# A change to a kernel

A Trainium2 kernel in Tile. Each change is traced through the code before it is run; then its result is given, and at the end why.

## The inputs

From the reference program:

~~~python
D_MODEL = 2048
BATCH = 1
SEQ = 256
DEPTH = 2
CHUNK = 64
N_GROUPS = 4
W_G = D_MODEL // N_GROUPS
D_MIX = N_GROUPS * W_G
GMLP_BLOCK = 128
GMLP_HEADS = 4
GMLP_HEAD_DIM = W_G // GMLP_HEADS
MLA_NOPE = 128
MLA_ROPE = 64
MLA_V = 128
MLA_HEADS = W_G // MLA_V
Q_LORA = 3 * D_MODEL // 16
KV_LORA = D_MODEL // 8
ROPE_THETA = 10000.0
Q_BLOCK = 128
SCONV_K = 3
CONF_K = 31
D_FF = 11 * D_MODEL // 4
FFN_K = 3
LN_EPS = 1e-5
RMS_EPS = 1e-6
ALPHA = (2.0 * DEPTH) ** 0.25
BETA = (8.0 * DEPTH) ** -0.25
IN_WIDTHS = (2 * W_G, Q_LORA, KV_LORA, MLA_ROPE, W_G, W_G, W_G, 2 * W_G)
IN_COLS = sum(IN_WIDTHS)
IN_SPLITS = tuple(sum(IN_WIDTHS[:i + 1]) for i in range(len(IN_WIDTHS) - 1))
kernel_name = "hybrid_headgroup_streaming_encoder"
_drawn_inputs = setup_inputs
def setup_inputs(seed: int = 0) -> dict:
    key = jax.random.key(seed)
    ks = jax.random.split(key, 32)
    L = DEPTH
    def nrm(k, shape, scale):
        return jax.random.normal(k, shape, jnp.float32) * scale
    return {
        "x": nrm(ks[0], (BATCH, SEQ, D_MODEL), 1.0),
        "c": nrm(ks[1], (BATCH, D_MODEL), 1.0),
        "w_mod": nrm(ks[2], (L, D_MODEL, 6 * D_MODEL), 0.5 * D_MODEL ** -0.5),
        "b_mod": nrm(ks[3], (L, 6 * D_MODEL), 0.01),
        "w_in": nrm(ks[4], (L, D_MODEL, IN_COLS), D_MODEL ** -0.5),
        "gmlp_ln_g": 1.0 + nrm(ks[5], (L, W_G), 0.02),
        "gmlp_ln_b": nrm(ks[6], (L, W_G), 0.02),
        "gmlp_w_s": nrm(ks[7], (L, GMLP_HEADS, GMLP_BLOCK, GMLP_BLOCK), GMLP_BLOCK ** -0.5),
        "gmlp_b_s": nrm(ks[8], (L, GMLP_HEADS, GMLP_BLOCK), 0.02),
        "mla_q_norm": 1.0 + nrm(ks[9], (L, Q_LORA), 0.02),
        "mla_w_uq": nrm(ks[10], (L, Q_LORA, MLA_HEADS * (MLA_NOPE + MLA_ROPE)), Q_LORA ** -0.5),
        "mla_kv_norm": 1.0 + nrm(ks[11], (L, KV_LORA), 0.02),
        "mla_w_ukv": nrm(ks[12], (L, KV_LORA, MLA_HEADS * (MLA_NOPE + MLA_V)), KV_LORA ** -0.5),
        "sconv_w": nrm(ks[13], (L, SCONV_K, W_G), SCONV_K ** -0.5),
        "conf_w_dw": nrm(ks[14], (L, CONF_K, W_G), CONF_K ** -0.5),
        "conf_b_dw": nrm(ks[15], (L, W_G), 0.02),
        "conf_ln_g": 1.0 + nrm(ks[16], (L, W_G), 0.02),
        "conf_ln_b": nrm(ks[17], (L, W_G), 0.02),
        "w_out": nrm(ks[18], (L, D_MIX, D_MODEL), BETA * D_MIX ** -0.5),
        "post_mix_g": 1.0 + nrm(ks[19], (L, D_MODEL), 0.02),
        "post_mix_b": nrm(ks[20], (L, D_MODEL), 0.02),
        "ffn_w_up": nrm(ks[21], (L, D_MODEL, 2 * D_FF), D_MODEL ** -0.5),
        "ffn_w_conv": nrm(ks[22], (L, FFN_K, D_FF), FFN_K ** -0.5),
        "ffn_b_conv": nrm(ks[23], (L, D_FF), 0.02),
        "ffn_w_down": nrm(ks[24], (L, D_FF, D_MODEL), BETA * D_FF ** -0.5),
        "post_ffn_g": 1.0 + nrm(ks[25], (L, D_MODEL), 0.02),
        "post_ffn_b": nrm(ks[26], (L, D_MODEL), 0.02),
    }
def setup_inputs(seed=0):
    import zlib
    import numpy as np
    out = dict(_drawn_inputs(seed))
    spreads = {}
    factors = {'b_mod': 4.303,
     'gmlp_ln_g': 8.0,
     'gmlp_ln_b': 8.0,
     'gmlp_b_s': 8.0,
     'mla_q_norm': 8.0,
     'mla_kv_norm': 8.0,
     'conf_b_dw': 8.0,
     'conf_ln_g': 8.0,
     'conf_ln_b': 8.0,
     'ffn_b_conv': 7.922}
    for name, (base, spread) in spreads.items():
        noise = np.random.default_rng([zlib.crc32(name.encode()), seed]).standard_normal(out[name].shape)
        drawn = base * np.exp(spread * noise) if base else spread * noise
        out[name] = __import__('jax').numpy.asarray(drawn.astype(out[name].dtype))
    for name, factor in factors.items():
        out[name] = (out[name] * factor).astype(out[name].dtype)
    return out
~~~

## The kernel

This version passes the check below. Parts that the changes do not touch are left out, as marked.

~~~python
from contextlib import ExitStack
import concourse.bass as bass
import concourse.tile as tile
from concourse import mybir
from concourse._compat import with_exitstack
F32 = mybir.dt.float32
F32R = mybir.dt.float32r
AF = mybir.ActivationFunctionType
ALU = mybir.AluOpType
AX = mybir.AxisListType
P = 128
D = 2048
S = 256
DEPTH = 2
W_G = 512
KT = D // P
D_FF = 5632
NF = D_FF // P
Q_LORA = 384
KV_LORA = 256
HEADS = 4
IN_COLS = 4288
C_UV, C_Q, C_SB, C_SC, C_AG = 0, 1024, 1728, 2240, 3264
ALPHA = (2.0 * DEPTH) ** 0.25
LN_EPS = 1e-5
RMS_EPS = 1e-6
ATT_SCALE = 192.0 ** -0.5
# ... lines 28 to 39 stand in the diff
MODS_AHEAD = 3
BATCHES = ((0, 4), (4, 4), (8, 4), (12, 4))
FEED_US, BLOCK_US, LEAD_US = 2.7, 0.432, 6.0
UQ_ORDER = [h * 192 + c for h in range(4) for c in range(128)] + [h * 192 + 128 + c for h in range(4) for c in range(64)]
PARAMS = 16 + 2 * (96 + 153 + 176)
class Packed:
    def __init__(self, nc, name, size):
        self.flat = nc.dram_tensor(f"in_{name}_dram", (size,), F32, kind="ExternalInput").ap()
        self.size, self.at, self.plan = size, 0, []
    def take(self, width, cut):
        at = self.at
        self.at += P * width
        assert self.at <= self.size
        self.plan.append((at, width, cut))
        return self.flat[at : at + P * width].rearrange("(p c) -> p c", p=P)
    def array(self, a):
        import numpy as np
        assert self.at == self.size == a.size
        flat = np.empty(self.size, np.float32)
        for at, width, cut in self.plan:
            flat[at : at + P * width] = cut(a).reshape(-1)
        return flat
def rows_of(l, k0, nk, c0, width):
    return lambda a: a[l, k0 * P : (k0 + nk) * P, c0 : c0 + width].reshape(nk, P, width).transpose(1, 0, 2)
@with_exitstack
def encoder_kernel(ctx: ExitStack, tc: tile.TileContext, A: dict, consts: bass.AP, out: bass.AP):
    nc = tc.nc
    pe, act, dve, pool = nc.tensor, nc.scalar, nc.vector, nc.gpsimd
    keep = ctx.enter_context(tc.tile_pool(name="keep", bufs=1))
    rawp = ctx.enter_context(tc.tile_pool(name="rawp", bufs=4))
    splitp = ctx.enter_context(tc.tile_pool(name="splitp", bufs=4))
    tmpp = ctx.enter_context(tc.tile_pool(name="tmpp", bufs=4))
    actp = ctx.enter_context(tc.tile_pool(name="actp", bufs=10))
    slotp = ctx.enter_context(tc.tile_pool(name="slotp", bufs=11))
    smallp = ctx.enter_context(tc.tile_pool(name="smallp", bufs=2))
    accp = ctx.enter_context(tc.tile_pool(name="accp", bufs=6, space=bass.MemoryType.PSUM))
    gatep = ctx.enter_context(tc.tile_pool(name="gatep", bufs=2))
# ... lines 77 to 88 left out
    def ident_act(o, i, scale, bias):
        return act.activation(out=o, in_=i, func=AF.Identity, scale=scale, bias=bias)
    def slot(name, dtype=F32):
        return slotp.tile([P, 1024], dtype, tag="slot", name=name)
    cst = keep.tile([P, 1024], F32, name="cst")
# ... lines 94 to 122 left out
        ps = acc_tile("ps_c")
        mm(ps, ones[0:1, :], crow[0:1, i * 512 : (i + 1) * 512], True, True)
        act.activation(out=crep[:, i * 512 : (i + 1) * 512], in_=ps, func=AF.Silu)
    at = [16 + l * 425 for l in range(DEPTH)]
    bcol = [par[:, at[l] : at[l] + 96] for l in range(DEPTH)]
    PM = [par[:, at[l] + 96 : at[l] + 249] for l in range(DEPTH)]
    PF = [par[:, at[l] + 249 : at[l] + 425] for l in range(DEPTH)]
    def plus_one(l, *ms):
        for m in ms:
            b = bcol[l][:, m * KT : (m + 1) * KT]
            dve.tensor_scalar(out=b, in0=b, scalar1=1.0, scalar2=None, op0=ALU.add)
    plus_one(0, SCALE_M)
    def rest_of_constants():
        nc.sync.dma_start(out=par[:, 112:PARAMS], in_=A["params"][:, 112:PARAMS])
        nc.sync.dma_start(out=cst[:, 128:1024], in_=consts[:, 128:1024])
        plus_one(0, SCALE_F, GATE_M, GATE_F)
        plus_one(1, SCALE_M, SCALE_F, GATE_M, GATE_F)
# ... lines 140 to 142 left out
    order_dep = mybir.DependencyInfo(mybir.DependencyClass.NoSync, mybir.DependencyReason.DATA)
    def mod_block(l, m, kt, col):
        raw = raw_tile("wmod")
        c0 = m * D + kt * P
        nc.sync.dma_start(out=raw, in_=A["w_mod"].take(D, lambda a: a[l, :, c0 : c0 + P].T))
        i = dve.scalar_tensor_tensor(
            out=raw, in0=raw, scalar=1.0, in1=crep, op0=ALU.mult, op1=ALU.mult, accum_out=col
# ... lines 150 to 154 left out
    GATES = [(l, m) for l in range(DEPTH) for m in (GATE_M, GATE_F)]
    chores = []
    def chore():
        if chores and chores[0]():
            chores.pop(0)
# ... lines 160 to 166 left out
    def column_steps(l, m, k0=0, k1=KT):
        if k0 == 0:
            columns[(l, m)] = [keep.tile([P, KT], F32, name=f"{n}_{l}_{m}") for n in ("sums", "mod")]
        sums, cols = columns[(l, m)]
        for kt in range(k0, k1):
            last_step[0] = mod_block(l, m, kt, sums[:, kt : kt + 1]).ins.name
            if kt == k1 - 1:
                dve.tensor_tensor(
                    out=cols[:, k0:k1], in0=sums[:, k0:k1], in1=bcol[l][:, m * KT + k0 : m * KT + k1], op=ALU.add
                )
                for j in range(k0, k1):
                    MOD[(l, m, j)] = cols[:, j : j + 1]
                if m in (GATE_M, GATE_F) and k1 == KT:
                    chores.extend(gate_rows(l, m, cols))
                if (l, m) == (0, SHIFT_F) and k1 == KT:
# ... lines 182 to 188 stand in the diff
        late["row"] = gatep.tile([P, D], F32, tag="gate", name="late_row")[:, : (KT - LATE) * P]
        pool.dma_start(out=late["row"], in_=line.rearrange("p k -> (p k)").partition_broadcast(P))
# ... lines 191 to 197 stand in the diff
                part = raw[:, h * n : (h + 1) * n]
                dve.scalar_tensor_tensor(
                    out=part, in0=part, scalar=1.0, in1=late["row"], op0=ALU.mult, op1=ALU.mult,
# ... lines 201 to 213 stand in the diff
            rows = keep.tile([KT, P], F32, tag="rows", name=f"rows_{l}_{m}")
            act.copy(rows, ps[0:KT, 0:P])
            nc.scalar.dma_start(out=line, in_=rows)
            return True
        def spread():
            if GATES.index((l, m)) > len(closed) + 1:
                return False
            g = gatep.tile([P, D], F32, tag="gate", name=f"gate_{l}_{m}")
            nc.sync.dma_start(out=g, in_=line.rearrange("k c -> (k c)").partition_broadcast(P))
            GATE[(l, m)] = g
            return True
# ... lines 225 to 231 stand in the diff
    def phase(l, name):
        pace["phase"] = name
        pace["rate"] = RATES[l][name]
    def pump():
        pace["credit"] += pace["rate"]
        while pace["credit"] >= 1.0:
            pace["credit"] -= 1.0
            next(mods, None)
    def need(l, m):
        rows = m in (GATE_M, GATE_F)
        last = LATE - 1 if (l, m) == (0, SHIFT_F) else KT - 1
        while (l, m) not in GATE if rows else (l, m, last) not in MOD:
            if rows and (l, m, KT - 1) in MOD:
                before = len(chores)
                chore()
                assert len(chores) < before
            else:
                assert next(mods, "end") != "end"
    pending = []
    postponed = []
    background = []
    def flush():
        while pending:
            pending.pop(0)()
    def drain_background():
        while background:
            background.pop(0)()
    def stream(load, products, bg=0):
        item = load()
        flush()
        pending.append(lambda: products(item))
# ... lines 263 to 268 stand in the diff
        if n > 0:
            hold[kind][1] = n - 1
            tc.add_manual_dep(i.ins, name, order_dep, reason="the norm is what the next products wait for")
    exact_turn = [0]
    def weights(w, k0, nk, c0, width, exact=False, spare=0):
        w, l = w
        n = nk * width
        if exact:
            parts, per = [], min(nk, max(1, 1024 // width))
            for k in range(0, nk, per):
                if spare:
                    r = slot("wexact")
# ... lines 281 to 285 left out
                nc.sync.dma_start(out=r[:, :m], in_=w.take(m, rows_of(l, k0 + k, per, c0, width)))
                for j in range(per):
                    parts.append((r[:, j * width : (j + 1) * width], None))
            return parts
        raw = raw_tile("wraw")
        nc.sync.dma_start(out=raw[:, :n], in_=w.take(n, rows_of(l, k0, nk, c0, width)))
        per = max(1, 1024 // width)
        parts = []
        for k in range(0, nk, per):
            m = per * width
            if k < spare:
                hi, lo = slot("thi", F32R), slot("tlo", F32R)
            else:
                hi = splitp.tile([P, 1024], F32R, tag="whi", name="whi")
                lo = splitp.tile([P, 1024], F32R, tag="wlo", name="wlo")
            r = raw[:, k * width : k * width + m]
            held(act.copy(hi[:, :m], r), "cast")
            i = dve.tensor_tensor(out=lo[:, :m], in0=r, in1=hi[:, :m].bitcast(F32), op=ALU.subtract)
            held(i, "split")
            for j in range(per):
                parts.append((hi[:, j * width : (j + 1) * width], lo[:, j * width : (j + 1) * width]))
        return parts
    def act_pair(name):
        both = actp.tile([P, 4 * S], F32R, tag="act", name=name).rearrange("p (k h t) -> p k h t", k=2, h=2)
        return [both[:, :, 0, :], both[:, :, 1, :], both]
# ... lines 311 to 319 stand in the diff
        box = {}
        def products(item, u):
            if u == 0:
                box["c"] = [acc_tile(f"{name}_c{i}") for i in range((ncm + 1) // 2)]
                box["t"] = [[acc_tile(f"{name}_t{t}{i}") for i in range(ntm)] for t in range(2)]
                box["h"] = list(hT)
            for part in (range(0, min(4, ncm)), range(4, ncm)):
                for k, (hi, lo) in enumerate(item):
                    kt = u * nk + k
                    st, sp = kt == 0, kt == KT - 1
                    for i in part:
                        o = box["c"][i // 2][:, (i % 2) * S : (i % 2 + 1) * S]
                        off = slice(i * P, (i + 1) * P)
                        first = st and i % 2 == 0
                        if lo is None:
                            mm(o, hi[:, off], hF(kt), first, sp)
                        else:
                            xh, xl = (h[:, kt % 2, :] for h in box["h"][kt // 2][:2])
                            mm(o, hi[:, off], xh, first, False)
                            mm(o, hi[:, off], xl, False, False)
                            mm(o, lo[:, off], xh, False, sp)
            for k, (hi, lo) in enumerate(item):
                kt = u * nk + k
                st, sp = kt == 0, kt == KT - 1
                for i in range(ntm):
                    off = slice(ncm * P + i * 512, ncm * P + (i + 1) * 512)
                    for t in range(2):
                        tok = slice(t * P, (t + 1) * P)
                        o = box["t"][t][i]
                        if lo is None:
                            mm(o, hF(kt)[:, tok], hi[:, off], st, sp)
                        else:
                            xh, xl = (h[:, kt % 2, tok] for h in box["h"][kt // 2][:2])
                            mm(o, xh, hi[:, off], st, False)
                            mm(o, xh, lo[:, off], False, False)
                            mm(o, xl, hi[:, off], False, sp)
        def load(u, spare=spare):
            return weights(w, u * nk, nk, c0, width, hF is not None, spare if u == 0 else 0)
        def end():
            then(box["c"], box["t"])
        return KT // nk, load, products, end, bg
    def group2(w, c0, name, then, bg=0, spare=0, apart=False):
        nk = 4
        box = {}
        def products(item, u):
            if u == 0:
                box["c"] = [acc_tile(f"{name}_c{i}") for i in range(4)]
                box["h"] = list(hT)
            if apart:
                for part in (range(0, 2), range(2, 4)) if u == 0 else (range(0, 4),):
                    for low in (0, 1):
                        for k, w_k in enumerate(item):
                            kt = u * nk + k
                            both = box["h"][kt // 2][2][:, kt % 2, :, :]
                            for i in part:
                                o, a = box["c"][i], w_k[low][:, i * P : (i + 1) * P]
                                if low:
                                    mm(o[:, :S], a, both[:, 0, :], False, kt == KT - 1)
                                else:
                                    mm(o, a, both.rearrange("p h t -> p (h t)"), kt == 0, False)
                return
            for part in (range(0, 2), range(2, 4)):
                for k, (hi, lo) in enumerate(item):
                    kt = u * nk + k
                    both = box["h"][kt // 2][2][:, kt % 2, :, :]
                    for i in part:
                        o = box["c"][i]
                        off = slice(i * P, (i + 1) * P)
                        mm(o, hi[:, off], both.rearrange("p h t -> p (h t)"), kt == 0, False)
                        mm(o[:, :S], lo[:, off], both[:, 0, :], False, kt == KT - 1)
        def load(u):
            return weights(w, u * nk, nk, c0, 512, False, spare if u == 0 else 0)
        return KT // nk, load, products, lambda: then(box["c"]), bg
    def latent_group(w, c0, name, then, hF=None, bg=0):
        nk = 2
        box = {}
        def products(item, u):
            if u == 0:
                box["wide"] = [acc_tile(f"{name}_w{t}")[:, 0:Q_LORA] for t in range(2)]
                box["narrow"] = [acc_tile(f"{name}_n{t}")[:, 0 : 704 - Q_LORA] for t in range(2)]
                box["h"] = list(hT)
            for k, (hi, lo) in enumerate(item):
                kt = u * nk + k
                st, sp = kt == 0, kt == KT - 1
                for t in range(2):
                    tok = slice(t * P, (t + 1) * P)
                    outs = ((box["wide"][t], slice(0, Q_LORA)), (box["narrow"][t], slice(Q_LORA, 704)))
                    if lo is None:
                        for o, c in outs:
                            mm(o, hF(kt)[:, tok], hi[:, c], st, sp)
                        continue
                    xh, xl = (h[:, kt % 2, tok] for h in box["h"][kt // 2][:2])
                    for o, c in outs:
                        mm(o, xh, hi[:, c], st, False)
                    for o, c in outs:
                        mm(o, xh, lo[:, c], False, False)
                    for o, c in outs:
                        mm(o, xl, hi[:, c], False, sp)
        def load(u):
            return weights(w, u * nk, nk, c0, 704, hF is not None)
        return KT // nk, load, products, lambda: then(box["wide"], box["narrow"]), bg
    hN, first = [], []
    def first_group(w, c0, then):
        parts = []
        for u in range(KT // 4):
            parts.extend(p for p, _ in weights(w, 4 * u, 4, c0, 512, True, int(u < 3)))
        def products(t):
            ps = acc_tile(f"first{t}")
            made = []
            for kt in range(KT):
                i = pe.matmul(
                    ps, hN[kt // 4][:, kt % 4, t * P : (t + 1) * P], parts[kt],
                    start=kt == 0, stop=kt == KT - 1, skip_group_check=True,
                )
                made.append(i.ins.name)
            pending.append(lambda: then(t, ps))
            return made
        first.append(products)
        flush()
        for u in range(KT // 4):
            pump()
    def run(g, ahead=0):
        units, load, products, end, bg = g
        loaded = []
        def get(u):
            while len(loaded) < min(u + 1 + (ahead if u > 0 else 0), units):
# ... lines 446 to 452 stand in the diff
    last_norm, last_power = [None, None], [None]
    def rstd_of(stats, name, want_nmr):
        mv = smallp.tile([P, 2], F32, tag="mv", name=f"mv_{name}", bufs=4)
        dve.bn_aggr(out=mv, in_=stats)
        r = smallp.tile([P, 2], F32, tag="rs", name=f"rs_{name}", bufs=4)
        dve.tensor_scalar(out=r[:, 0:1], in0=mv[:, 1:2], scalar1=LN_EPS, scalar2=None, op0=ALU.add)
        last_power[0] = power(r[:, 0:1], r[:, 0:1])
        if want_nmr:
            last_norm[0] = dve.scalar_tensor_tensor(
                out=r[:, 1:2], in0=mv[:, 0:1], scalar=-1.0, in1=r[:, 0:1], op0=ALU.mult, op1=ALU.mult
# ... lines 463 to 467 left out
    def to_hN(t, q, r, l, m_shift, m_scale, after=None):
        xn = tmp_tile("xn")
        i = ident_act(xn, X[t][:, q * 512 : (q + 1) * 512], r[:, 0:1], r[:, 1:2])
        if t == 0 and q >= 2:
            tc.add_manual_dep(i.ins, turned[q - 2], order_dep, reason="the first blocks' products come first")
        ps = ms_tile("ps_xT")
        for j in range(4):
            i = pe.transpose(ps[:, j * P : (j + 1) * P], xn[:, j * P : (j + 1) * P], ident)
            if after is not None:
                tc.add_manual_dep(i.ins, after, order_dep, reason="the other tile's products come first")
        for j in range(4):
            src, dst = ps[:, j * P : (j + 1) * P], hN[q][:, j, t * P : (t + 1) * P]
            sc = MOD[(l, m_scale, 4 * q + j)]
            without = (l, m_shift) == (0, SHIFT_F) and 4 * q + j >= LATE
            sh = None if without else MOD[(l, m_shift, 4 * q + j)]
            if t == 0 or j % 2 == 0:
                if without:
                    last_norm[1] = act.activation(out=dst, in_=src, func=AF.Copy, scale=sc)
                else:
                    last_norm[1] = ident_act(dst, src, sc, sh)
                turned[q] = last_norm[1].ins.name
            elif without:
                last_norm[0] = dve.tensor_scalar(out=dst, in0=src, scalar1=sc, scalar2=None, op0=ALU.mult)
            else:
                last_norm[0] = dve.tensor_scalar(
                    out=dst, in0=src, scalar1=sc, scalar2=sh, op0=ALU.mult, op1=ALU.add
                )
    CHUNKS = ((0, 1024), (1024, 512), (1536, 512))
    def out_proj(l, stage, w, src, order, gate_of, name, post_g, post_b, before, then, plain=0, bg=0):
# ... lines 497 to 499 left out
        def products(t, item, ps, u, nk):
            parts, acts = item
            for k, (hi, lo) in enumerate(parts):
                st = u == 0 and k == 0
                sp = (u + 1) * nk == nkt and k == nk - 1
                n = len(ps[t])
                cols = [slice(i * 512, (i + 1) * 512) for i in range(n)]
                ahi, alo = acts[k]
                ah = ahi[:, t * P : (t + 1) * P]
                if lo is None:
                    for i in range(n):
                        mm(ps[t][i], ah, hi[:, cols[i]], st, sp)
                    continue
                for i in range(n):
                    mm(ps[t][i], ah, hi[:, cols[i]], st, False)
                for i in range(n):
                    mm(ps[t][i], ah, lo[:, cols[i]], False, False)
                al = alo[:, t * P : (t + 1) * P]
                for i in range(n):
                    mm(ps[t][i], al, hi[:, cols[i]], False, sp)
# ... lines 520 to 547 left out
        def norm(t):
            gb = box["gb"]
            mv, r = rstd_of(stats[t], f"{name}p{t}", False)
            if then is not None:
                junk = acc_tile("junk")
                sums = smallp.tile([P, 16], F32, tag="sums", name=f"sums_{name}{t}")
# ... lines 554 to 601 left out
        for c0, width in CHUNKS:
# ... lines 603 to 606 left out
            def load(u, c0=c0, width=width, nk=nk, units=units, last=last):
                item = load_unit(u, c0, width, nk, units, last)
# ... lines 609 to 669 left out
    def mixers(l, w_in, Y, hF=None, first_mod=None, quarter=None):
# ... lines 671 to 713 left out
        def conv_d(glu):
            yd = slot("convD").rearrange("p (j s) -> p j s", j=4)
            def tap(j, k):
                if k == 30:
                    ident_act(yd[:, j, :], glu[:, j, :], CW(30, j), CB(j))
                else:
# ... lines 720 to 727 left out
                    if scales:
                        tc.add_manual_dep(i.ins, scales.pop(), data_dep, reason="the power's operands share a port with this")
            scaled = []
            def taps(k):
# ... lines 732 to 735 left out
                if len(scaled) < 4:
                    scaled.append(actp.tile([P, 1024], F32, tag="act", name="scaled").rearrange("p (j s) -> p j s", j=4))
                t, n = scaled[(29 - k) % 4], S - 30 + k
                for j in range(4):
                    i = act.activation(out=t[:, j, :n], in_=glu[:, j, :n], func=AF.Copy, scale=CW(k, j))
                    if attended:
                        tc.add_manual_dep(i.ins, attended[0], order_dep, reason="the latents come first")
# ... lines 743 to 757 left out
        def norm_d(yd):
            box = {}
            def mean():
                Y["d"] = slot("yd").rearrange("p (j s) -> p j s", j=4)
# ... lines 762 to 764 left out
            def centred():
                for j in range(4):
                    dve.scalar_tensor_tensor(
                        out=yd[:, j, :], in0=box["mean"][:, :S], scalar=-1.0 / W_G, in1=yd[:, j, :],
                        op0=ALU.mult, op1=ALU.add,
# ... lines 770 to 781 left out
            def deviation():
                rd = smallp.tile([P, 4], F32, tag="rd", name="rd")
                dve.tensor_scalar(
                    out=rd[:, 0:2], in0=box["var"][:, 0:2], scalar1=1.0 / W_G, scalar2=LN_EPS, op0=ALU.mult, op1=ALU.add
# ... lines 786 to 788 left out
                for t in range(2):
                    dve.tensor_scalar(
                        out=dg[:, t * P : (t + 1) * P], in0=ident, scalar1=rd[:, 2 + t : 3 + t], scalar2=None, op0=ALU.mult
# ... lines 792 to 796 left out
            def scaled():
                for j in range(4):
                    dve.tensor_tensor(out=yd[:, j, :], in0=yd[:, j, :], in1=box["r"][:, :S], op=ALU.mult)
                for j in range(4):
                    act.activation(out=Y["d"][:, j, :], in_=yd[:, j, :], func=AF.Silu, scale=CG(j), bias=CLB(j))
            return [mean, centred, variance, deviation, spread, scaled]
        def mix_u(cps, _):
            Y["a"] = slot("ya").rearrange("p (j s) -> p j s", j=4)
            for b in range(2):
                act.activation(
                    out=Y["a"][:, 2 * b : 2 * b + 2, :],
                    in_=cps[b].rearrange("p (j s) -> p j s", j=2),
                    func=AF.Gelu_apprx_tanh,
                )
        def joined_u(cps):
            Y["a"] = slot("ya").rearrange("p (j s) -> p j s", j=4)
            for b, t in joined(cps):
                act.activation(out=Y["a"][:, 2 * b : 2 * b + 2, :], in_=t, func=AF.Gelu_apprx_tanh)
# ... lines 815 to 821 stand in the diff
            nc.sync.dma_start(out=ga, in_=A["gmlp"][l])
            wT = ga[:, 0:512].rearrange("p (h i) -> p h i", h=4)
            pool.memset(wT[64:128, :, 0:64], 0.0)
            for t in range(2):
                st = smallp.tile([P, 1, 6], F32, tag="stA", name="stA")
                dve.bn_stats(out=st[:, 0, :], in_=va[:, t, :])
                mv, r = rstd_of(st, f"A{t}", False)
                dve.scalar_tensor_tensor(
                    out=va[:, t, :], in0=va[:, t, :], scalar=mv[:, 0:1], in1=ga[:, 512:1024], op0=ALU.subtract, op1=ALU.mult
                )
                dve.scalar_tensor_tensor(
                    out=va[:, t, :], in0=va[:, t, :], scalar=r[:, 0:1], in1=ga[:, 1024:1536], op0=ALU.mult, op1=ALU.add
                )
            for b in range(2):
# ... lines 836 to 843 left out
                for t in range(2):
                    dve.tensor_tensor(
# ... lines 846 to 848 left out
                        op=ALU.add,
                    )
                dve.tensor_tensor(
# ... lines 852 to 854 left out
                    op=ALU.mult,
                )
        def mix_b(wide, narrow):
            if hF is None:
                wq0, wq1, wkv = raw_tile("wq0"), raw_tile("wq1"), raw_tile("wkv")
                WQ = [wq0[:, 0:768], wq0[:, 768:1536], wq1[:, 0:768]]
                WKV = [wkv[:, 0:1024], wkv[:, 1024:2048]]
            else:
                WQ = [actp.tile([P, 1024], F32, tag="act", name=f"wq{j}")[:, 0:768] for j in range(3)]
                WKV = [actp.tile([P, 1024], F32, tag="act", name=f"wkv{j}") for j in range(2)]
# ... lines 865 to 871 left out
            if hF is not None:
                for _ in range(MODS_AHEAD):
                    next(mods, None)
                stepped.append(last_step[0])
# ... lines 876 to 901 left out
        def attend(WQ, WKV, lat, q01, rr):
            qg = slot("qg")[:, :768].rearrange("p (j s) -> p j s", j=3)
            kvr = slot("kvr")[:, :768].rearrange("p (j s) -> p j s", j=3)
            def behind(i):
                if stepped:
                    tc.add_manual_dep(i.ins, stepped[0], order_dep, reason="these steps' weights land before the latents turn")
# ... lines 908 to 1123 left out
    def by_blocks(l, w_in, hF, first_mod, quarter, mix_d, mix_u, gelu_v, mix_v, mix_b, mix_c, mix_e):
# ... lines 1125 to 1129 left out
        at = {"mods": 0, "dma": 10.0, "dve": 15.0, "pe": 0.0}
# ... lines 1131 to 1154 left out
        def keep_part(g, ps):
            if len(parts[g]) < len(BATCHES) - 1:
                both = actp.tile([P, 1024], F32, tag="act", name=f"part{g}")
                for i in range(2):
                    act.copy(both[:, i * 512 : (i + 1) * 512], ps[i])
                parts[g].append(both)
            else:
                parts[g].append(ps)
        def total(g):
            *sums, ps = parts[g]
            for other in sums[1:]:
                dve.tensor_tensor(out=sums[0], in0=sums[0], in1=other, op=ALU.add)
            halves = [sums[0][:, i * 512 : (i + 1) * 512] for i in range(2)]
            for i in range(2):
                dve.tensor_tensor(out=halves[i], in0=ps[i], in1=halves[i], op=ALU.add)
# ... lines 1170 to 1172 left out
        for k0, nkt in BATCHES:
            accV = [ms_tile(f"V{l}_{t}") for t in range(2)]
# ... lines 1175 to 1184 left out
            keep_part("V", accV)
            if k0 + nkt == KT:
                mix_d(accD, None)
                mix_u(accU, None)
                for t, v in enumerate(total("V")):
                    gelu_v(t, v)
            es = []
            for kt in range(k0, k0 + nkt, 2):
                es.extend(load(kt, 2, C_SB, 512))
            accE = [ms_tile(f"E{l}_{i}") for i in range(2)]
            for kt, w in enumerate(es, k0):
                channels(accE, kt, w, kt == k0, kt == k0 + nkt - 1)
            keep_part("E", accE)
        sumE = total("E")
        postponed.append(mix_v)
        phase(l, "B")
        run(latent_group(w_in, C_Q, f"B{l}", mix_b, hF=hf, bg=STEPS[l]["B"]))
        phase(l, "C")
        def mix_ce(cps, tps):
            mix_c(cps, tps)
            mix_e(sumE, None)
        run(group(w_in, C_SC, 1024, f"C{l}", mix_ce, hF=hf, bg=STEPS[l]["C"]), 2)
    def ffn_up(l, G):
        pf = PF[l]
        w = (A["ffn_w_up"], l)
# ... lines 1210 to 1216 stand in the diff
                    t = tmp_tile("second").rearrange("p (j s) -> p j s", j=2)
                    for i in range(2):
                        act.copy(t[:, i, :], cps[2 * b + i][:, S:])
                        out.append(t[:, i, :])
                return out
            def gated(cps, j0=j0):
                G.append(slot("g").rearrange("p (j s) -> p j s", j=4))
                for i, t in enumerate(second(cps)):
                    dve.tensor_tensor(out=G[j0 // 4][:, i, :], in0=cps[i][:, :S], in1=t, op=ALU.add)
                conv(j0)
            def conv(j0):
                if l == 0 and j0 < 8:
                    late["then"].append([lambda j=j0 + i: gate_late(j) for i in range(4)])
                else:
                    background.extend([lambda j=j0 + i: gate_conv(j) for i in range(4)])
            def gate_late(j):
                x = G[j // 4][:, j % 4, :]
                ident_act(x, x, 1.0, late["sums"][:, j : j + 1])
                gate_conv(j)
            def gated_first(t, ps):
                if t == 0:
                    G.append(slot("g").rearrange("p (j s) -> p j s", j=4))
                rows = tmp_tile("gt")
                act.copy(rows, ps)
                pt = ms_tile("ps_gT")
                for j in range(4):
                    pe.transpose(pt[:, j * P : (j + 1) * P], rows[:, j * P : (j + 1) * P], ident)
                dve.tensor_copy(G[0][:, :, t * P : (t + 1) * P], pt.rearrange("p (j s) -> p j s", j=4))
                if t == 1:
                    conv(0)
            def gate_conv(j):
                x = G[j // 4][:, j % 4, :]
                u = tmp_tile("u")[:, :S]
                ident_act(u, x, col(2, j), col(3, j))
                for k, sh in ((1, 1), (0, 2)):
                    dve.scalar_tensor_tensor(
# ... lines 1253 to 1274 stand in the diff
                    dve.tensor_tensor(out=t, in0=cps[i][:, :S], in1=t, op=ALU.add)
                    g = G[j0 // 4][:, i, :]
                    dve.tensor_tensor(out=g, in0=g, in1=t, op=ALU.mult)
# ... lines 1278 to 1286 stand in the diff
            products(item, u)
            for kt in range(max(LATE, 4 * u), 4 * u + 4):
                h, col = hN[kt // 4][:, kt % 4, :], MOD[(0, SHIFT_F, kt)]
                hi, lo = (x[:, kt % 2, :] for x in hT[kt // 2][:2])
                ident_act(hi, h, 1.0, col)
                dve.scalar_tensor_tensor(
                    out=lo, in0=h, scalar=col, in1=hi.bitcast(F32), op0=ALU.add, op1=ALU.subtract
                )
        return units, load, then, end, bg
    def normed_T(hF):
        mvs, rs = [], []
        for t in range(2):
# ... lines 1299 to 1302 left out
            mvs.append(mv)
            rs.append(r)
        powers = last_power[0].ins.name
        spare = acc_tile("spare")
        def warm(i, n):
            for _ in range(n):
                j = pe.matmul(spare[:, :P], ident, ident, start=True, stop=True, skip_group_check=True)
                tc.add_manual_dep(j.ins, i.ins.name, order_dep, reason="the transposes come first")
        def quarter(q, after):
            for t, (mv, r) in enumerate(zip(mvs, rs)):
# ... lines 1313 to 1316 left out
                i = ident_act(xn, X[t][:, q * 512 : (q + 1) * 512], r[:, 0:1], r[:, 1:2])
                if after is not None:
                    tc.add_manual_dep(i.ins, after, order_dep, reason="the first block's products come first")
# ... lines 1320 to 1324 left out
                dst = hF[q][:, :, t * P : (t + 1) * P]
                act.copy(dst, ps.rearrange("p (j t) -> p j t", j=4))
        return quarter, powers
    def first_mod_of(hF, powers):
        sums = {}
        def block(kt, m):
            if m == SHIFT_M:
                sums[kt] = keep.tile([P, 2], F32, name=f"sums_0_{kt}")
            i = mod_block(0, m, kt, sums[kt][:, m : m + 1])
            if m == SHIFT_M:
                if kt == 0:
                    tc.add_manual_dep(i.ins, powers, data_dep, reason="the power's operands share a port with this")
                return
            both = keep.tile([P, 2], F32, name=f"mod_0_{kt}")
            bias = bcol[0].rearrange("p (m k) -> p m k", m=6)[:, 0:2, kt]
            dve.tensor_tensor(out=both, in0=sums[kt], in1=bias, op=ALU.add)
            sh, sc = both[:, 0:1], both[:, 1:2]
            h = hF[kt // 4][:, kt % 4, :]
            return ident_act(h, h, sc, sh).ins.name
# ... lines 1344 to 1349 left out
    def modulated(l, m_shift, m_scale):
        made = []
        def then(t, r):
# ... lines 1353 to 1370 left out
    for l in range(DEPTH):
        Y = {}
        if l == 0:
            hF = [slot(f"hF{q}").rearrange("p (j s) -> p j s", j=4) for q in range(4)]
            quarter, powers = normed_T(hF)
            mixers(l, (A["w_in"], l), Y, hF, first_mod_of(hF, powers), quarter)
        else:
            mixers(l, (A["w_in"], l), Y)
        phase(l, "out")
        out_proj(
# ... lines 1381 to 1383 left out
            lambda i, Y=Y: Y["abcd"[i]],
# ... lines 1385 to 1392 left out
            bg=STEPS[l]["out"],
        )
        G = []
        ffn_up(l, G)
        phase(l, "down")
        out_proj(
            l,
            "down",
            (A["ffn_w_down"], l),
            lambda i, G=G: G[i],
            list(range(NF)),
            gate(l, GATE_F),
# ... lines 1405 to 1407 left out
            needs(l + 1, SHIFT_M, SCALE_M) if l + 1 < DEPTH else None,
            modulated(l + 1, SHIFT_M, SCALE_M) if l + 1 < DEPTH else None,
# ... lines 1410 to 1413 left out
def _params(v):
    import numpy as np
    cols = lambda a: a.reshape(-1, P).T
    parts = [cols(v["c"])]
    for l in range(DEPTH):
# ... lines 1419 to 1421 left out
        ):
            parts.append(cols(v[name][l]))
    return np.ascontiguousarray(np.concatenate(parts, axis=1))
def _gmlp(v):
    import numpy as np
    w = np.transpose(v["gmlp_w_s"], (0, 3, 1, 2)).reshape(DEPTH, P, W_G)
    rows = [v["gmlp_ln_g"], v["gmlp_ln_b"], v["gmlp_b_s"].reshape(DEPTH, W_G)]
    rows = [np.broadcast_to(r[:, None, :], (DEPTH, P, W_G)) for r in rows]
    return np.ascontiguousarray(np.concatenate([w] + rows, axis=2))
# ... lines 1431 to 1439 stand in the diff
    rot64 = np.zeros((64, 64), np.float32)
    for r in range(32):
        rot64[r + 32, r] = -1.0
        rot64[r, r + 32] = 1.0
    rot = np.zeros((128, 128), np.float32)
    rot[:64, :64] = rot64
    rot[64:, 64:] = rot64
    c = np.zeros((128, 1024), np.float32)
# ... lines 1448 to 1453 left out
    inv = (10000.0 ** (-np.arange(0, 64, 2, dtype=np.float64) / 64.0)).astype(np.float32)
    ang = (np.arange(256, dtype=np.float32)[None, :] * inv[:, None]).astype(np.float32)
    c[:, 512:768] = np.tile(np.cos(ang.astype(np.float64)), (4, 1)).astype(np.float32)
    c[:, 768:1024] = np.tile(np.sin(ang.astype(np.float64)), (4, 1)).astype(np.float32)
    return c
def build(inputs):
    import numpy as np
    import concourse.bacc as bacc
    nc = bacc.Bacc("TRN2", target_bir_lowering=False, num_devices=1)
    v = {name: np.asarray(a, dtype=np.float32) for name, a in inputs.items()}
    arrays, A = {}, {}
    direct = {name: v[name] for name in _PLAIN}
    direct.update(params=_params(v), gmlp=_gmlp(v), consts=_constants(), late=_late(v))
    for name, a in direct.items():
        a = np.ascontiguousarray(a)
# ... lines 1469 to 1473 left out
    out = nc.dram_tensor("out_0_dram", (1, S, D), F32, kind="ExternalOutput").ap()
# ... lines 1475 to 1484 left out
~~~

## The check

Each version is built for the chip and then run in the instruction-level simulator with its race detector on. The run must end, and the outputs must be finite and agree with the reference within bounds. A version can fail by a data race, a semaphore race, a deadlock, NaN or inf, wrong values, a read of memory that it has not written, or a refusal by the build. The simulator fills memory that was never written with NaN and refuses most reads of bytes that still belong to an earlier tile. Tile gives a tile its slot at its first write; tiles of one tag take their slots in the order in which the code first writes them, while other ready work may be reordered; a deadlock over slots is found when the kernel is built.

## Change 1, to the kernel above

~~~diff
--- before.py
+++ after.py
@@ -28,12 +28,12 @@
 NEG = -1e30
 SHIFT_M, SCALE_M, GATE_M, SHIFT_F, SCALE_F, GATE_F = range(6)
 RATES = [
-    dict(B=1.3, attend=1.3, C=1.9, out=1.0, out_next=0.0, out_last=0.0, up_first=1.0, up=0.75, down=0.7, down_next=0.7, down_last=0.0),
-    dict(D=1.0, U=0.0, V=0.0, B=0.0, C=0.0, E=0.9, attend=0.0, out=0.6, out_next=0.6, out_last=0.0, up_first=0.3, up=0.3, down=0.7, down_next=0.7, down_last=0.0),
+    dict(B=1.3, attend=1.3, C=1.9, out=1.0, out_next=0.0, out_last=0.0, up_first=0.5, up_late=0.75, up_renewed=0.25, up=0.75, down=0.7, down_next=0.7, down_last=0.0),
+    dict(D=1.0, U=0.0, V=0.0, B=0.0, C=0.0, E=0.9, attend=0.0, out=0.6, out_next=0.6, out_last=0.0, up_first=0.3, up_late=0.3, up_renewed=0.3, up=0.3, down=0.7, down_next=0.7, down_last=0.0),
 ]
 STEPS = [
     dict(B=1, C=6, out=2, up=2),
-    dict(U=7, B=4, C=4, E=8, out=0, up=2),
+    dict(U=6, B=(1, 4, 5, 5, 5, 5, 5, 5), C=4, E=8, out=0, up=2),
 ]
 PLAIN_UNITS = 2
 LATE = 8
@@ -182,7 +182,7 @@
                     chores.append(lambda: late_row(cols[:, LATE:KT]))
             yield
             chore()
-    late = {"sums": keep.tile([P, 12], F32, name="late"), "then": []}
+    late = {"sums": keep.tile([P, 16], F32, name="late"), "then": [], "tasks": []}
     def late_row(cols):
         line = dramp.tile([P, KT - LATE], F32, name="line_late")
         pool.dma_start(out=line, in_=cols)
@@ -191,7 +191,7 @@
         return True
     def late_steps():
         n = (KT - LATE) * P
-        for i in range(6):
+        for i in range(8):
             raw = raw_tile("wlate")
             nc.sync.dma_start(out=raw, in_=A["late"][i])
             for h in range(2):
@@ -201,13 +201,13 @@
                     accum_out=late["sums"][:, 2 * i + h : 2 * i + h + 1],
                 )
             if i % 2 == 1:
-                background.extend(late["then"].pop(0))
+                late["tasks"].extend(late["then"].pop(0))
             yield
             chore()
     def gate_rows(l, m, cols):
         line = dramp.tile([KT, P], F32, name=f"line_{l}_{m}")
         def turn():
-            if pace["phase"] in ("up_first", "up"):
+            if pace["phase"].startswith("up"):
                 return False
             ps = ms_tile("ps_gate")
             pe.transpose(ps[0:KT, 0:P], cols, ident)
@@ -225,7 +225,7 @@
         return [turn, spread]
     mods = mod_stream(
         [(0, GATE_M), (0, SCALE_F), (0, SHIFT_F, 0, LATE), (0, SHIFT_F, LATE, KT)]
-        + [(0, GATE_F, 0, 4), late_steps, (0, GATE_F, 4, KT), (1, SHIFT_M), (1, SCALE_M)]
+        + [(0, GATE_F, 0, 3), late_steps, (0, GATE_F, 3, KT), (1, SHIFT_M), (1, SCALE_M)]
         + [(1, GATE_M), (1, SHIFT_F), (1, SCALE_F), (1, GATE_F)]
     )
     pace = {"rate": 0.0, "credit": 0.0, "phase": None}
@@ -263,6 +263,8 @@
         pump()
         for _ in range(min(bg, len(background))):
             background.pop(0)()
+        if late["tasks"]:
+            late["tasks"].pop(0)()
     hold = {"cast": [None, 0], "split": [None, 0], "mod": [None, 0]}
     def held(i, kind):
         name, n = hold[kind]
@@ -311,9 +313,10 @@
     hT = []
     def new_hT():
         hT[:] = [act_pair("hT") for _ in range(KT // 2)]
+    last_cast = [None]
     def split(dst, src):
         hi, lo = dst[:2]
-        act.copy(hi, src)
+        last_cast[0] = act.copy(hi, src).ins.name
         dve.tensor_tensor(out=lo, in0=src, in1=hi.bitcast(F32), op=ALU.subtract)
     def group(w, c0, width, name, then, ntm=0, nk=2, hF=None, bg=0, spare=0):
         ncm = (width - 512 * ntm) // P
@@ -446,7 +449,8 @@
                 loaded.append(load(len(loaded)))
             return loaded[u]
         for u in range(units):
-            stream(lambda: get(u), lambda item, u=u: products(item, u), bg)
+            n = bg[u] if isinstance(bg, tuple) else bg
+            stream(lambda: get(u), lambda item, u=u: products(item, u), n)
             pending.extend(postponed)
             postponed.clear()
         pending.append(end)
@@ -815,7 +819,9 @@
         def gelu_v(t, ps):
             if t == 0:
                 Y["v"] = slot("va").rearrange("p (t c) -> p t c", t=2)
-            act.activation(out=Y["v"][:, t, :], in_=ps, func=AF.Gelu_apprx_tanh)
+            i = act.activation(out=Y["v"][:, t, :], in_=ps, func=AF.Gelu_apprx_tanh)
+            if hF is None:
+                tc.add_manual_dep(i.ins, last_cast[0], order_dep, reason="the norm is what the next products wait for")
         def mix_v():
             ua, va = Y["a"], Y["v"]
             ga = raw_tile("gmlp")
@@ -1210,7 +1216,7 @@
         col = lambda k, j: pf[:, k * NF + j : k * NF + j + 1]
         for c0 in range(0, D_FF, 512):
             gi, j0 = c0 // 512, c0 // P
-            phase(l, "up_first" if gi == 0 else "up")
+            phase(l, "up_first" if gi == 0 else "up_late" if gi == 1 else "up")
             def second(cps):
                 out = []
                 for b in range(2):
@@ -1253,22 +1259,17 @@
                         out=u[:, sh:], in0=x[:, : S - sh], scalar=col(k, j), in1=u[:, sh:], op0=ALU.mult, op1=ALU.add
                     )
                 act.activation(out=x, in_=u, func=AF.Silu)
-            def value_late(i):
-                v0, v1 = late["values"]
-                for j in (2 * i, 2 * i + 1):
-                    g = G[0][:, j, :]
-                    dve.scalar_tensor_tensor(
-                        out=g, in0=v0[:, j, :], scalar=late["sums"][:, 8 + j : 9 + j], in1=g, op0=ALU.add, op1=ALU.mult
-                    )
-                g = G[1][:, 2 * i : 2 * i + 2, :]
-                dve.tensor_tensor(out=g, in0=g, in1=v1[:, 2 * i : 2 * i + 2, :], op=ALU.mult)
-            def valued_late(cps):
-                v = actp.tile([P, 1024], F32, tag="act", name="value").rearrange("p (j s) -> p j s", j=4)
-                late.setdefault("values", []).append(v)
+            def valued_late(cps, gi=gi):
+                v = slot("value").rearrange("p (j s) -> p j s", j=4)
                 for i, t in enumerate(second(cps)):
                     dve.tensor_tensor(out=v[:, i, :], in0=cps[i][:, :S], in1=t, op=ALU.add)
-                if len(late["values"]) == 2:
-                    late["then"].append([lambda i=i: value_late(i) for i in range(2)])
+                def value(j):
+                    g = G[gi][:, j, :]
+                    dve.scalar_tensor_tensor(
+                        out=g, in0=v[:, j, :], scalar=late["sums"][:, 8 + 4 * gi + j : 9 + 4 * gi + j], in1=g,
+                        op0=ALU.add, op1=ALU.mult,
+                    )
+                late["then"].append([lambda j=j: (value(j), value(j + 1)) for j in (0, 2)])
             def valued(cps, j0=j0):
                 drain_background()
                 for i, t in enumerate(second(cps)):
@@ -1278,9 +1279,12 @@
             if gi == 0:
                 first_group(w, c0, gated_first)
             else:
-                g = group2(w, c0, f"g{l}{gi}", gated, bg=STEPS[l]["up"] if l == 0 and gi == 2 else 0)
-                run(renewing(g) if l == 0 and gi == 1 else g)
-            run(group2(w, D_FF + c0, f"v{l}{gi}", valued_late if l == 0 and gi < 2 else valued, bg=STEPS[l]["up"]))
+                run(group2(w, c0, f"g{l}{gi}", gated))
+            if gi < 2:
+                phase(l, "up_renewed" if gi == 1 else "up_late")
+            v = group2(w, D_FF + c0, f"v{l}{gi}", valued_late if l == 0 and gi < 2 else valued, bg=STEPS[l]["up"])
+            run(renewing(v) if l == 0 and gi == 1 else v)
+        assert not late["tasks"] and not late["then"]
     def renewing(g):
         units, load, products, end, bg = g
         def then(item, u):
@@ -1431,9 +1435,9 @@
 def _late(v):
     import numpy as np
     w = v["ffn_w_up"][0, LATE * P :].reshape(KT - LATE, P, 2 * D_FF)
-    groups = [w[:, :, c : c + 512] for c in (0, 512, D_FF)]
-    w = np.concatenate(groups, axis=2).reshape(KT - LATE, P, 6, 2, P)
-    return np.ascontiguousarray(w.transpose(2, 4, 3, 1, 0).reshape(6, P, 2 * P * (KT - LATE)))
+    groups = [w[:, :, c : c + 1024] for c in (0, D_FF)]
+    w = np.concatenate(groups, axis=2).reshape(KT - LATE, P, 8, 2, P)
+    return np.ascontiguousarray(w.transpose(2, 4, 3, 1, 0).reshape(8, P, 2 * P * (KT - LATE)))
 def _constants():
     import numpy as np
     eye = np.eye(128, dtype=np.float32)
~~~

### Trace

1. Hunks in order.
- `RATES`, `STEPS`: new phases `up_late` and `up_renewed`; layer 1's `B` becomes a tuple of 8.
- `late`: `sums` grows from 12 to 16 columns (16 B per partition), and a `tasks` list is added.
- `late_steps`: 8 steps instead of 6; closures go to `late["tasks"]`.
- `turn`: `startswith("up")`.
- `mods`: `GATE_F` is cut at 3.
- `stream`: runs one late task per call.
- `split` records `last_cast`; `run` indexes a tuple `bg`; `gelu_v` gains a manual edge.
- `ffn_up`: `valued_late` uses tag "slot" rather than "act"; renewal moves from gate group 1 to value group 1; a closing assert is added.
- `_late`: 8 blocks of 256 columns.

2. Which products lack the shift? `without` drops SHIFT_F for `4 * q + j >= LATE`. `renewing` calls `products(item, u)` and then rewrites `hi, lo` for kt from 8. With renewal on value 1, the groups gate 0, value 0, gate 1 and value 1 all use the unshifted rows. Each unit is rewritten only after its own products, so value 1 is entirely unshifted and gate 2 entirely shifted. Four groups of four columns need 16 sums, matching the tile.

3. Layout of `late`. The concatenation holds gate columns 0..1023, then value columns 0..1023. The reshape gives (k, p, i, h, o) and the transpose (i, o, h, p, k). Each row of `raw` has two halves of n = 1024 in p-major, k-minor order, as the line is spread by `"p k -> (p k)"`. Step i writes columns 2i and 2i+1. Thus 0..3 are gate 0, 4..7 gate 1, 8..11 value 0 and 12..15 value 1. `gate_late(j)` and `8 + 4 * gi + j` agree.

4. Does the order of `late["then"]` agree with the order of the sums? Entries are appended as groups end: gate 0, value 0, gate 1, value 1. `pop(0)` comes after i = 1, 3, 5, 7. Hence i = 3 releases value 0 while columns 8..11 are still unwritten. In the old code the two values formed one last entry, so this mismatch is new. Whether it bites depends on when the tasks are traced.

5. Counting steps, taking the stream to stand just after `(0, SHIFT_F, 0, LATE)` at entry and credit 0. `first_group` pumps 4 × 0.5 = 2; value 0 adds 3; gate 1 adds 3, giving 8. Value 1 adds 4 × 0.25, giving 9. Shift takes 8 steps and the GATE_F head 3, so late step i is step 12 + i. In gate 2 the running totals are 9.75, 10.5, 11.25, 12 (i = 0). In value 2:
- 12.75: nothing.
- 13.5: i = 1, releases gate 0, task g0.
- 14.25: i = 2, task g1.
- 15: i = 3, releases value 0, task g2.

In gate 3:
- 15.75: task g3.
- 16.5: i = 4 writes columns 8 and 9, then the task reads 8 and 9.
- 17.25: i = 5 writes 10 and 11 and releases gate 1; the task reads 10 and 11.
- 18: i = 6 writes 12 and 13; first gate 1 task, whose columns i = 2, 3 wrote.

In value 3, 19.5 gives i = 7 with columns 14 and 15; value 1's tasks come after gate 1's. `pump()` precedes the task within `stream`, so every read follows its write here.

6. How much margin is there? Let x be the total at the pump that releases gate 0, between 13 and 13.75. The first value 0 task runs four pumps later at x + 3, at least 16, so i = 4 is always done. The second runs at x + 3.75, and needs 17: it fails only for x below 13.25. At entry credit c the total before gate 2 is 9 + c, so the failing credits are about 0.25 to 0.5. B gives 8 × 1.3 = 10.4 and C 8 × 1.9 = 15.2; the `out` rates are whole or zero. If no other pump occurs, c is 0.6 and x = 9.6 + 3.75 = 13.35, and the second task sees 17.1. The places that set `attend` and count its pumps, and those of `out`, are left out, so this margin cannot be proved.

7. Is MOD for kt 8..15 present at renewal? It is set at the eighth shift step, reached by the end of gate 1 at total 8. Renewal's unit 2 is flushed in value 1's fourth stream, later. `late_row` is a chore run at the next step, before late step 0 at step 12, with four chances to run. `late["row"]` therefore exists.

8. Task order on the data. Gate 0's four `gate_late` calls precede value 0 in the list, and gate 1's precede value 1. `value` multiplies the activated gate by v + sum with a [P,1] scalar; all operands are SBUF F32 on VectorE, and each `v[:, i, :]` was written by `valued_late`. The Trainium skill, on VectorE scalar operands, allows that per-partition read. The closing assert holds by about gate 4.

9. Slots of tag "slot", 11 of them. G takes 11 in the end, and the two values add two. The values are last read around value 3 or gate 4, when G holds about five tiles. Freed slots serve the later g tiles; the six `wexact` tiles are finished with the first group's products. The longer life of `hN` ends with value 1's products, before the peak. In "act", eight `hT` tiles remain and two value tiles leave, easing it.

10. Remaining hunks. `startswith` on None would raise, but `turn` needs 16 finished GATE_M steps, and `pump` has rate 0 until a phase is set. The tuple has 8 entries and the latent group KT // 2 = 8 units. Layer 1 gives 24 + 35 background pops if U has four units, against 60 before; the number of items is left out. `last_cast` is set by earlier splits, and both instructions are on ScalarE, whose queue is strict FIFO by the skill's PSUM page; the edge points from earlier to later code. GATE_F's slices 0:3 and 3:16 cover all columns; `turn` waits for k1 == KT.

11. In layer 0's `ffn_up`, `background` now receives only convolutions from j0 = 8 on, and `valued` drains them before multiplying. Late groups never go through it, so the two paths work on different tiles of `G`.

12. Weighing. The riskiest access is value 0's second task reading `late["sums"]` columns 10 and 11, released one pair of steps early. Four gate tasks ahead of it, one per `stream`, delay it past i = 5 for most credits, including the one derived from the printed rates; `pump()` standing before `late["tasks"].pop(0)()` closes it. If the credit falls in the bad window, a read of unwritten memory would come first. The forecast is a pass, with that reservation.

Verdict before the run: it passes the check (chance of passing: 69 in 100).

### Result

The version read memory that it had not written, or went out of bounds.

~~~text
RuntimeError: Attempt to read data for sbuf tensor late_118 (id: 15) accessed memory that's uninitialized
~~~

## Trying a fix

Steps 4 and 6 found it: value 0 is released at i = 3, before its columns 8 to 11 of `late["sums"]`, the tensor `late_118`. The message names no column. A repair must match column order to the order of `late["then"]`, so that no credit matters.

~~~diff
--- before.py
+++ after.py
@@ -1238,5 +1238,6 @@
             def gate_late(j):
                 x = G[j // 4][:, j % 4, :]
-                ident_act(x, x, 1.0, late["sums"][:, j : j + 1])
+                at = j + 4 * (j // 4)
+                ident_act(x, x, 1.0, late["sums"][:, at : at + 1])
                 gate_conv(j)
             def gated_first(t, ps):
@@ -1267,5 +1268,5 @@
                     g = G[gi][:, j, :]
                     dve.scalar_tensor_tensor(
-                        out=g, in0=v[:, j, :], scalar=late["sums"][:, 8 + 4 * gi + j : 9 + 4 * gi + j], in1=g,
+                        out=g, in0=v[:, j, :], scalar=late["sums"][:, 4 + 8 * gi + j : 5 + 8 * gi + j], in1=g,
                         op0=ALU.add, op1=ALU.mult,
                     )
@@ -1436,5 +1437,5 @@
     import numpy as np
     w = v["ffn_w_up"][0, LATE * P :].reshape(KT - LATE, P, 2 * D_FF)
-    groups = [w[:, :, c : c + 1024] for c in (0, D_FF)]
+    groups = [w[:, :, c : c + 512] for c in (0, D_FF, 512, D_FF + 512)]
     w = np.concatenate(groups, axis=2).reshape(KT - LATE, P, 8, 2, P)
     return np.ascontiguousarray(w.transpose(2, 4, 3, 1, 0).reshape(8, P, 2 * P * (KT - LATE)))
~~~

The sums now come as gate 0, value 0, gate 1, value 1, in columns 0 to 3, 4 to 7, 8 to 11 and 12 to 15. Each `pop(0)` follows exactly the two steps that write its four columns, whatever the credit. Shapes, tile counts and the order of traced instructions stay. The new risk is a slip between host layout and indices, which recounts correctly; wrong values or a race elsewhere, hidden until now, remain possible. Chance of passing: 84 in 100.

The patched version passed the check.

The pass bears out that the uninitialised read is gone; the patched version was not run on a chip. It cures the fault: each release follows its columns' two steps, and nothing printed of the change is given up. "A repair must match column order" is too strong: holding value 0's release until after `i = 5` would also do. `pop(0)` still needs its group already appended. The three hunks were tested only together.

## Why change 1 failed

The rule comes from the code: a task may read only sums whose steps are traced before it. Here nothing but its release, or a check of its own, can ensure that at every credit. Before the change the two values formed the last entry, released after all 12 sums of the old layout were written. On a chip the read would take stale SBUF bytes as the shift, so the values would be harmed.

The trace in hindsight. Step 4 found the mismatch, but steps 5, 6 and 12 let it go. Step 5 began by "taking the stream to stand just after" the first part of the shift and never checked it. `need` sets only a minimum there; `pump` may already have gone further.

Step 6 then tried only a fractional entry credit. The 0.75 rate does not divide one, so a lead of whole steps also moves x. With its own 0.6 and a lead of two steps, the total before gate 2 is 11.6, so x = 13.1. The second value 0 task comes at 16.85, and `i = 5` needs 17. That lead is an example, not run; B, C and `MODS_AHEAD` alone supply 10.4 + 15.2 + 3 of the 40 steps before entry, and `out` adds 1.0 per pump.

Step 6's "so i = 4 is always done" is not general either, since it takes every pump at 0.75. With 0.6 and a lead of four steps, gate 0 is released in value 1 at 0.25 per pump, and the first value 0 task comes at 15.1, while `i = 4` needs 16. Which of value 0's two tasks came too early in the run depends on lines left out.

Step 12 named `pump()` before `late["tasks"].pop(0)()` as the closing line. It adds credit and guarantees no late step.

To carry over. When a change queues deferred consumers in one order and produces their scalars in another, check that each consumer is traced after the writes of every column it reads, at any pace; a release placed after those writes is one way. Pacing credit that happens to separate them is not an ordering.
